# A change to a kernel

A Trainium2 kernel in Tile. Each change is traced through the code before it is run; then its result is given, and at the end why.

## The inputs

From the reference program:

~~~python
D_MODEL = 1024
BATCH = 1
SEQ = 1024
DEPTH = 1
A_HEADS = 8
A_HEAD_DIM = 64
A_QK = A_HEADS * 2 * A_HEAD_DIM
A_V = A_HEADS * 2 * A_HEAD_DIM
Q_BLOCK = 128
M_HEADS = 4
M_INNER = D_MODEL
M_HEAD_DIM = M_INNER // M_HEADS
CONV_WIDTH = 4
CHUNK = 64
NUM_BUCKETS = 32
MAX_DISTANCE = 128
D_FF = 4 * D_MODEL
N_IN = 2 * A_QK + A_V + 4 * M_INNER + 2 * M_HEADS + 2 * D_MODEL
EPS = 1e-6
kernel_name = "hybrid_diffattn_mlstm_gated_block"
_drawn_inputs = setup_inputs
def setup_inputs(seed: int = 0) -> dict:
    key = jax.random.key(seed)
    ks = jax.random.split(key, 24)
    nrm = lambda k, shape, sc: jax.random.normal(k, shape, jnp.float32) * sc
    gain = lambda k, shape: 1.0 + 0.02 * jax.random.normal(k, shape, jnp.float32)
    return {
        "x": nrm(ks[0], (BATCH, SEQ, D_MODEL), 1.0),
        "c": nrm(ks[1], (BATCH, D_MODEL), 1.0),
        "w_ada": nrm(ks[2], (DEPTH, D_MODEL, 6 * D_MODEL), 0.5 * D_MODEL ** -0.5),
        "b_ada": nrm(ks[3], (DEPTH, 6 * D_MODEL), 0.02),
        "norm_mix_g": gain(ks[4], (DEPTH, D_MODEL)),
        "norm_ffn_g": gain(ks[5], (DEPTH, D_MODEL)),
        "w_in": nrm(ks[6], (DEPTH, D_MODEL, N_IN), D_MODEL ** -0.5),
        "b_igate": nrm(ks[7], (DEPTH, M_HEADS), 0.1),
        "b_fgate": jnp.linspace(3.0, 6.0, M_HEADS, dtype=jnp.float32)[None, :] + nrm(ks[8], (DEPTH, M_HEADS), 0.1),
        "qn_g": gain(ks[9], (DEPTH, A_HEAD_DIM)),
        "kn_g": gain(ks[10], (DEPTH, A_HEAD_DIM)),
        "lam_qk": nrm(ks[11], (DEPTH, 4, A_HEAD_DIM), 0.1),
        "subln_g": gain(ks[12], (DEPTH, 2 * A_HEAD_DIM)),
        "rel_table": nrm(ks[13], (NUM_BUCKETS, A_HEADS), 0.5),
        "conv_w": nrm(ks[14], (DEPTH, CONV_WIDTH, 2 * M_INNER), CONV_WIDTH ** -0.5),
        "conv_b": nrm(ks[15], (DEPTH, 2 * M_INNER), 0.02),
        "mhn_g": gain(ks[16], (DEPTH, M_HEAD_DIM)),
        "w_a": nrm(ks[17], (DEPTH, A_V, D_MODEL), A_V ** -0.5),
        "w_m": nrm(ks[18], (DEPTH, M_INNER, D_MODEL), M_INNER ** -0.5),
        "w_out": nrm(ks[19], (DEPTH, D_MODEL, D_MODEL), D_MODEL ** -0.5),
        "w_ff1": nrm(ks[20], (DEPTH, D_MODEL, D_FF), D_MODEL ** -0.5),
        "w_ff2": nrm(ks[21], (DEPTH, D_FF, D_MODEL), D_FF ** -0.5),
    }
def setup_inputs(seed=0):
    import zlib
    import numpy as np
    out = dict(_drawn_inputs(seed))
    spreads = {}
    factors = {'norm_mix_g': 8.0,
     'norm_ffn_g': 6.206,
     'b_igate': 64.0,
     'qn_g': 8.0,
     'kn_g': 8.0,
     'lam_qk': 6.873,
     'subln_g': 32.024,
     'rel_table': 2.852,
     'conv_b': 64.0,
     'mhn_g': 34.288}
    for name, (base, spread) in spreads.items():
        noise = np.random.default_rng([zlib.crc32(name.encode()), seed]).standard_normal(out[name].shape)
        drawn = base * np.exp(spread * noise) if base else spread * noise
        out[name] = __import__('jax').numpy.asarray(drawn.astype(out[name].dtype))
    for name, factor in factors.items():
        out[name] = (out[name] * factor).astype(out[name].dtype)
    return out
~~~

## The kernel

This version passes the check below. Parts that the changes do not touch are left out, as marked.

~~~python
import math
from contextlib import ExitStack
import concourse.bass as bass
import concourse.tile as tile
from concourse import mybir
from concourse._compat import with_exitstack
F32 = mybir.dt.float32
F32R = mybir.dt.float32r
BF16 = mybir.dt.bfloat16
AF = mybir.ActivationFunctionType
ALU = mybir.AluOpType
AX = mybir.AxisListType
PSUM = bass.MemoryType.PSUM
DRAM = bass.MemoryType.DRAM
P = 128
S = 1024
D = 1024
NT = S // P
KT = D // P
AH = 8
MH = 4
# ... lines 22 to 37 left out
):
# ... lines 39 to 41 left out
    cp = ctx.enter_context(tc.tile_pool(name="cp", bufs=1))
    dp = ctx.enter_context(tc.tile_pool(name="dp", bufs=1, space=DRAM))
    wp = ctx.enter_context(tc.tile_pool(name="wp", bufs=2))
# ... lines 45 to 48 left out
    def wt(tag, shape, name, dt=F32):
        return sp.tile(shape, dt, name=name, tag=tag, bufs=BUFS[tag])
# ... lines 51 to 58 left out
    mv_d = dp.tile([S, D], F32, name="mv_d")
# ... lines 60 to 100 left out
    emn = cp.tile([P, NT, MH], F32, name="emn")
    wk = cp.tile([P, 3, 2, MH], F32, name="wk")
    at = cp.tile([P, 3, 2, MH], F32, name="at")
    dec = cp.tile([P, 2, MH], F32, name="dec")
    turn = [0]
    def split_lo(dst, src, hi, pool=None):
# ... lines 107 to 109 left out
        return (nc.gpsimd if pool else nc.vector).tensor_tensor(dst, src, hi.bitcast(F32), op=ALU.subtract)
    def load_w(parts, n, pool=None, factor=None):
        hi = wp.tile([P, 2048], F32R, name="w_hi", tag="wh")
        lo = wp.tile([P, 2048], F32R, name="w_lo", tag="wl")
        for q, (src, sel) in enumerate(parts):
            st = wp.tile([P, 1024], F32, name="w_st", tag="ws", bufs=2)
            m = src.shape[1]
            nc.sync.dma_start(st.rearrange("p (n c) -> p n c", n=m), src)
            sv = st.rearrange("p (n c) -> p n c", n=m)
# ... lines 119 to 133 left out
    class ActX:
        def __init__(self, name):
            self.t = [[xp.tile([P, 4, S], F32R, name=f"{name}{r}{i}", tag="x") for i in range(2)] for r in range(2)]
        def at(self, k, t0, n):
            return tuple(self.t[r][k // 4][:, k % 4, t0:t0 + n] for r in range(2))
    class ActY:
# ... lines 140 to 142 left out
        def at(self, k, t0, n):
            return self.h[k][:, t0:t0 + n], self.l[k][:, t0:t0 + n]
# ... lines 145 to 150 left out
    def next_w(more=True):
        ahead()
        w = plan.pop(0)[0]
        if more:
# ... lines 155 to 160 left out
    def proj_feat(a, w, o, c0, t0, n=512):
        for k in range(KT):
            bh, bl = a.at(k, t0, n)
            mm3(o, w[0][:, k, c0:c0 + P], w[1][:, k, c0:c0 + P], bh, bl, k == 0, k == KT - 1)
    def feat_steps(a, get_w, c0, t0, tag, out):
        box = []
        def step(q):
            if not q:
                box.append(bank(tag, "ps"))
            w = get_w()
            for k in range(q * KT // 2, (q + 1) * KT // 2):
                bh, bl = a.at(k, t0, 512)
                mm3(box[0], w[0][:, k, c0:c0 + P], w[1][:, k, c0:c0 + P], bh, bl, k == 0, k == KT - 1)
            if q == 2 - 1:
                out(box[0])
        return [lambda q=q: step(q) for q in range(2)]
    def tok_steps(a, get_w, j, tag, out):
        box = []
        def step(t, q):
            if not box:
                box.append(bank(tag, "ps"))
            w = get_w()
            for k in range(q * KT // 1, (q + 1) * KT // 1):
                ah, al = a.at(k, (j + t) * P, P)
                mm3(box[0][:, t * 256:(t + 1) * 256], ah, al, w[0][:, k, :], w[1][:, k, :], k == 0, k == KT - 1)
            if t and q == 1 - 1:
                out(box[0])
        return [lambda t=t, q=q: step(t, q) for t in range(2) for q in range(1)]
    def once(load):
        box = []
        def get():
            if not box:
                box.append(load())
            return box[0]
        return get
    def rsqrt(dst, src, n, scale):
        nc.vector.tensor_scalar(dst, src, scale, EPS, op0=ALU.mult, op1=ALU.add)
        nc.gpsimd.tensor_tensor(dst, dst, nhalf[:, 0:n], op=ALU.pow)
    def rsqrt_newton(dst, src, n, scale):
        nt = cp.tile([P, 2, 16], F32, name="nt", tag="nt", bufs=2)
        aa, tt = nt[:, 0, 0:n], nt[:, 1, 0:n]
        nc.vector.tensor_scalar(aa, src, scale, EPS, op0=ALU.mult, op1=ALU.add)
        nc.scalar.activation(dst, aa, AF.Ln)
        nc.scalar.activation(dst, dst, AF.Exp, scale=-0.5)
        nc.vector.tensor_tensor(tt, dst, dst, op=ALU.mult)
        nc.vector.scalar_tensor_tensor(tt, tt, -0.5, aa, op0=ALU.mult, op1=ALU.mult)
        nc.vector.scalar_tensor_tensor(dst, tt, 1.5, dst, op0=ALU.add, op1=ALU.mult)
    def run(steps):
        for f in steps:
            f()
    def weave(main, filler):
        done = 0
        for i, f in enumerate(main):
            f()
            want = (i + 1) * len(filler) // len(main)
            run(filler[done:want])
            done = want
    load = [0.0, 0.0]
    def busy(n):
        load[0] += n
    def passed(n):
        load[:] = [max(0.0, v - n) for v in load]
    def pick(pool=None, n=1):
        if pool is None:
            pool = load[1] + 3 * n < load[0] + n
        load[int(pool)] += 3 * n if pool else n
# ... lines 227 to 231 left out
    def parts(dst, src, pool=None, n=1):
        nc.scalar.activation(dst[0], src, AF.Copy)
        split_lo(dst[1], src, dst[0], pick(pool, n))
    def mm_block(ps, a, b, first):
        for k in range(4):
            (ah, al), (bh, bl) = a(k), b(k)
            for r, (p, q) in enumerate(((ah, bh), (ah, bl), (al, bh))):
# ... lines 239 to 243 left out
    def ws_tile():
        return wp.tile([P, 1024], F32, name="w_st", tag="ws", bufs=2)
    def w_tile():
        wturn[0] += 1
        return wp.tile([P, 2048], F32R, name="w_op", tag="wh" if wturn[0] % 2 else "wl")
    B = {}
    class Group:
# ... lines 251 to 264 left out
        def load_first(self):
            st = ws_tile().rearrange("p (k c) -> p k c", k=KT)
            nc.sync.dma_start(st, self.w[:, self.cs[0]:self.cs[0] + P].rearrange("(k p) c -> p k c", p=P))
            t = w_tile().rearrange("p (s r k c) -> p s r k c", s=2, r=2, k=4)
            for s in range(2):
                self.operand(1 + s, t[:, s], st[:, s * 4:s * 4 + 4, :])
# ... lines 271 to 274 left out
        def load(self):
            st, n, (c0, c1) = [], self.n, self.cs
            for q in range(2):
                w = self.w[q * 512:(q + 1) * 512]
                if n == P:
                    v = self.raw().rearrange("p (k c) -> p k c", k=4)
                    vs = [v[:, :, 0:P], v[:, :, P:2 * P]]
                    if c1 == c0 + P:
                        nc.sync.dma_start(v, w[:, c0:c0 + 256].rearrange("(k p) c -> p k c", p=P))
                        st.append(vs)
                        continue
                else:
                    vs = [self.raw().rearrange("p (k c) -> p k c", k=4) for _ in range(2)]
                for v, c in zip(vs, (c0, c1)):
                    nc.sync.dma_start(v, w[:, c:c + n].rearrange("(k p) c -> p k c", p=P))
                st.append(vs)
            self.st = st
        def weights(self, order):
            (a11, a21), (a12, a22) = self.st
            n, p = self.n // P, self.pool
            for q, i in enumerate(order):
                if n == 2:
                    t = w_tile().rearrange("p (r k c) -> p r k c", r=2, k=4)
                else:
                    if q % 2 == 0:
                        t2 = w_tile().rearrange("p (s r k c) -> p s r k c", s=2, r=2, k=4)
                    t = t2[:, q % 2]
                src = {1: a11, 2: a12, 4: a22, 5: a21, 6: a11, 3: a12, 7: None}[i]
                if i == 7:
                    src = self.s3()
                    sub(src, a11, a21, *p, n=n)
                elif i == 5:
                    add(a21, a21, a22, *p, n=n)
                elif i == 6:
                    sub(a11, a21, a11, *p, n=n)
                elif i == 3:
                    sub(a12, a12, a11, *p, n=n)
                self.operand(i, t, src)
        def s3(self):
            return wt("f", [P, 4, P], "s3")
        def p1(self):
# ... lines 316 to 320 left out
        def p2(self):
# ... lines 322 to 324 left out
        def p7(self):
# ... lines 326 to 330 left out
        def p5(self):
# ... lines 332 to 335 left out
        def p6(self):
# ... lines 337 to 341 left out
        def p3(self):
            for n in self.ns:
                self.prod(3, n, self.pb[n], False)
                self.out(0, 1, n, self.pb[n], self.m1[n], None)
        def p4(self):
# ... lines 347 to 356 stand in the diff
    nc.vector.tensor_scalar(th, th, 0.5, 0.5, op0=ALU.mult, op1=ALU.add)
    nc.vector.tensor_tensor(cond, ccol, th, op=ALU.mult)
    ssx = cp.tile([P, NT], F32, name="ssx")
    shg = cp.tile([P, 2, KT], F32, name="shg")
    gsc = cp.tile([P, KT], F32, name="gsc")
# ... lines 362 to 373 left out
    def x_turn(j):
        xt = xs.pop(j)
# ... lines 376 to 379 left out
    def x_out(j):
        for q, tp in enumerate(tps.pop(j)):
# ... lines 382 to 402 left out
    def modulate(q):
# ... lines 404 to 416 left out
        def step(n):
            m, k = n // 2, n % 2 * 2
            v = xT[q][m][:, k:k + 2, :]
            for i in range(2):
                kk = q * 4 + k + i
                vi, g, b = v[:, i, :], gsc[:, kk:kk + 1], shg[:, 0, kk:kk + 1]
                if q:
                    pin(nc.vector.tensor_scalar(vi, vi, g, b, op0=ALU.mult, op1=ALU.add))
                else:
                    pin(nc.scalar.activation(vi, vi, AF.Identity, bias=b, scale=g))
            hh, hl = (hT.t[r][q][:, k:k + 2, m * 256:(m + 1) * 256] for r in range(2))
            pin(nc.scalar.activation(hh, v, AF.Copy))
            run(rest[-1:])
            rest.append(lambda: pin(split_lo(hl, v, hh, n % 2 > 0)))
            if n == 7:
                run(rest[-1:])
        return [lambda n=n: step(n) for n in range(8)]
    gb = cp.tile([P, 8], F32, name="gb")
    def first_unit(wgs):
        w = next_w(False)
        ops = [bank("mm" if jj < 2 else "pa", "ops") for jj in range(4)]
        gps = [bank("pb", "gps") for _ in range(2)]
# ... lines 439 to 463 left out
    def out_gate(ps, h, g, into=None):
# ... lines 465 to 468 left out
        nc.sync.dma_start(tok_rows(mo_d, h * 256, g), mo.rearrange("p (t c) -> p t c", t=2))
    def tok_rows(d, c0, g):
        return d[g * 256:(g + 1) * 256, c0:c0 + 256].rearrange("(t p) c -> p t c", p=P)
# ... lines 472 to 474 left out
            nc.scalar.copy(gs[:, i * 512:(i + 1) * 512], gps[i][0:16, :])
        nc.sync.dma_start(gs_d, gs)
    def ml_gates():
# ... lines 478 to 483 stand in the diff
        tv = tp[:, 0:128].rearrange("p (t r) -> p t r", r=16)
        nc.vector.tensor_tensor(z, tv[:, :, 0:8], gb.unsqueeze(1).to_broadcast([P, NT, 8]), op=ALU.add)
        nc.vector.tensor_tensor(z, tv[:, :, 8:16], z, op=ALU.add)
        zf = z[:, :, 4:8]
        lcol = cp.tile([P, NT, MH], F32, name="lcol")
# ... lines 489 to 493 left out
        rep = wt("f", [P, NT, 2, 8, MH], "rep")
        for r, v in enumerate((lcol, cold)):
            nc.vector.tensor_copy(rep[:, :, r, :, :], v.unsqueeze(2).to_broadcast([P, NT, 8, MH]))
# ... lines 497 to 502 stand in the diff
                nc.tensor.transpose(
                    tp[0:64, t * P:(t + 1) * P], rep[:, q * 4 + t, :, :, :].rearrange("p r i h -> p (r i h)"), ident
                )
# ... lines 506 to 510 left out
        nc.sync.dma_start(k0, k_rows[0])
        nc.sync.dma_start(k1, k_rows[1])
        zf = wt("v", [32, S], "zf")
        nc.vector.tensor_tensor(zf, lf, k0, op=ALU.mult)
# ... lines 515 to 520 stand in the diff
        mcol = wt("f", [P, NT, MH], "mcol")
        nc.vector.tensor_copy(mcol, tp[:, 0:256].rearrange("p (t r) -> p t r", r=32)[:, :, 0:4])
        nc.vector.tensor_scalar(emn, mcol, -1.0, 88.0, op0=ALU.mult, op1=ALU.min)
# ... lines 524 to 526 left out
        for q, (m, v) in enumerate(((tri_le, lcol), (ones, lcol), (end_row, mcol))):
            nc.tensor.matmul(lps[:, q * 32:(q + 1) * 32], lhsT=m, rhs=flat(v), start=True, stop=True)
        ll = wt("f", [P, 3, NT, MH], "ll")
# ... lines 530 to 542 left out
        for v in (wk, at, dec):
            nc.scalar.activation(v, v, AF.Exp)
    def ada_unit(u):
# ... lines 546 to 557 stand in the diff
                    if kk == 0:
                        nc.vector.tensor_scalar(ac, stv[:, k, :], cond[:, 0:1], None, op0=ALU.mult)
                    else:
                        nc.vector.scalar_tensor_tensor(
                            ac, stv[:, k, :], cond[:, kk:kk + 1], ac, op0=ALU.mult, op1=ALU.add
                        )
        def total():
            ac = box[0]
            ps = bank("pa", "adp")
            if u < 4 or u >= 12:
                nc.tensor.matmul(ps[:, 0:256], lhsT=ones, rhs=ac, start=True, stop=True)
# ... lines 569 to 573 left out
            else:
                for t in range(2):
                    nc.tensor.matmul(
                        ps[:, 2 * t:2 * t + 2], lhsT=ac[:, t * P:(t + 1) * P], rhs=ones[:, 0:2], start=True, stop=True
# ... lines 578 to 583 left out
        return gather, total
    def gate_unit(i):
        dst = (sga_d, sgm_d)[i // 4]
        f = (i % 4) * 256
        get_w = once(next_w)
# ... lines 589 to 595 stand in the diff
        ), [])
    class Conv(Group):
        def __init__(self, i, h):
# ... lines 599 to 610 left out
        def conv(self, t):
            ch, u = self.ch + t, crow[t]
            scl = (0.5, 0.5 / 16.0)[self.i]
            ac = wt("b", [P, S], "cv")
            nc.scalar.activation(ac, u, AF.Identity, bias=cvb[:, ch:ch + 1], scale=cvw[:, 3, ch:ch + 1])
            for s in range(1, 4):
                nc.vector.scalar_tensor_tensor(
                    ac[:, s:S], u[:, 0:S - s], cvw[:, 3 - s, ch:ch + 1], ac[:, s:S], op0=ALU.mult, op1=ALU.add
                )
            nc.scalar.activation(u, ac, AF.Tanh, scale=0.5 / scl)
            nc.vector.scalar_tensor_tensor(ac, u, 1.0, ac, op0=ALU.add, op1=ALU.mult)
            busy(8)
            nc.sync.dma_start(mq_d[ch * P:(ch + 1) * P, :], ac)
    class Tok(Group):
        def __init__(self, *what):
# ... lines 626 to 632 stand in the diff
        def s3(self):
            return cr[0].rearrange("p (k c) -> p k c", k=4)
        def out(self, t, hf, n, a, b, into):
            (kind, h), g = self.what[t], hf * 2 + n
            c = into
            if b is not None:
                if c is None:
                    c = wt("f", [P, 512], "c")
                add(c, a, b, None if (t, hf) == (1, 1) else False)
            if kind == "o":
                if c is None:
                    c = wt("f", [P, 512], "c")
                    out_gate(a, h, g, c)
                else:
                    out_gate(c, h, g, c)
                return
            if c is None:
                c = wt("f", [P, 512], "c")
                nc.scalar.activation(c, a, AF.Copy)
            nc.sync.dma_start(tok_rows(mv_d if kind == "v" else av_d, h * 256, g), c.rearrange("p (t c) -> p t c", t=2))
    def ml_in(h, hd):
        def half(hf):
            if hf == 0:
                hd.update(qk={}, kc=[wt("b", [P, S], "kc") for _ in range(2)], v=[], o=[])
                for t in range(2):
                    nc.sync.dma_start(hd["kc"][t], mq_d[D + (h * 2 + t) * P:D + (h * 2 + t + 1) * P, :])
            ts_ = slice(hf * 512, hf * 512 + 512)
            q = wt("u", [P, 2, 512], "qr")
            nc.sync.dma_start(q, mq_d[h * 256:(h + 1) * 256, ts_].rearrange("(t p) s -> p t s", p=P))
            for i in (1, 0):
                for t in range(2):
# ... lines 664 to 671 stand in the diff
            nc.gpsimd.memset(vt[:, :, 1, 256:258].bitcast(F32), 0.0)
            hd["v"].append(vt)
            mo = wt("m", [P, 2, 256], "mo")
            nc.sync.dma_start(mo, tok_rows(mo_d, h * 256, g))
            hd["o"].append(mo)
# ... lines 677 to 683 stand in the diff
                bass.AP(
                    tensor=ea_d.tensor, offset=ea_d.offset + (g * 8 + h) * S + g * 256,
# ... lines 686 to 691 stand in the diff
                    blk, blk, pattern=[[1, P]], compare_op=ALU.is_ge, fill=NEG, base=0, channel_multiplier=-1
                )
# ... lines 694 to 699 stand in the diff
                ss = slice((g % 2 * 2 + b) * P, (g % 2 * 2 + b + 1) * P)
                for k in range(2):
                    q, kk = hd["qk"][0, k, g // 2], hd["qk"][1, k, g // 2]
                    mm3(st[:, b * 256:(b + 1) * 256], kk[:, 0, ss], kk[:, 1, ss], q[:, 0, tg], q[:, 1, tg], k == 0, k == 1)
            exf = ex.rearrange("p b t -> p (b t)")
            nc.vector.tensor_tensor(exf, st, exf, op=ALU.mult)
            sw = wt("e", [P, 2, 512], "sw", F32R)
            nc.scalar.activation(sw[:, 0, :], exf, AF.Copy)
            nc.vector.tensor_tensor(sw[:, 1, :], exf, sw[:, 0, :].bitcast(F32), op=ALU.subtract)
            state["sw", g] = sw
        def sums(g):
            nums = state["num", g] = [bank("pb", "num") for _ in range(2)]
            sw = state.pop(("sw", g))
            for b in range(2):
                v = hd["v"][g]
# ... lines 715 to 720 left out
        def keys(g):
            tp = bank("pb", "tp")
            for b in range(2):
                for t in range(2):
                    o = (b * 2 + t) * P
                    nc.tensor.transpose(tp[:, o:o + P], hd["kc"][t][:, (2 * g + b) * P:(2 * g + b + 1) * P], ident)
            kt = state["kt", g] = wt("e", [P, 2, 2, 256], "kt", F32R)
# ... lines 728 to 733 left out
        def carry(g):
            kt = state.pop(("kt", g))
            cps = [bank("pa", "cps") for _ in range(2)]
            for k in range(2):
                ks = slice(k * P, (k + 1) * P)
                for b in range(2):
                    mm3(
                        cps[k][:, 0:258], kt[:, 0, b, ks], kt[:, 1, b, ks], hd["v"][g][:, b, 0, :],
                        hd["v"][g][:, b, 1, :],
                        b == 0, b == 1,
                    )
            if g == 0:
                state["cm"] = wt("f", [P, 2, 258], "cm")
            cm = state["cm"]
# ... lines 748 to 754 left out
            ch = state["ch", g + 1] = wt("e", [P, 2, 2, 258], "ch", F32R)
            nc.scalar.activation(ch[:, 0], cm, AF.Copy)
            nc.vector.tensor_tensor(ch[:, 1], cm, ch[:, 0].bitcast(F32), op=ALU.subtract)
        def inter(g):
            ch = state.pop(("ch", g))
            it = state["it", g] = wt("f", [P, 2, 258], "it")
            for tt in range(2):
                ts_ = slice(g % 2 * 256 + tt * P, g % 2 * 256 + (tt + 1) * P)
                ps = bank("pa", "ips")
                for k in range(2):
                    q = hd["qk"][0, k, g // 2]
                    mm3(ps[:, 0:258], q[:, 0, ts_], q[:, 1, ts_], ch[:, 0, k, :], ch[:, 1, k, :], k == 0, k == 1)
                nc.scalar.activation(it[:, tt, :], ps[:, 0:258], AF.Copy, scale=at[:, g - 1, tt, h:h + 1])
# ... lines 768 to 774 stand in the diff
                num = nums[tt][:, 0:258]
                if g:
                    nc.vector.tensor_tensor(it[:, tt, :], num, it[:, tt, :], op=ALU.add)
                    num = it[:, tt, :]
                dn = cp.tile([P, 1], F32, name="dn", tag="dn", bufs=2)
# ... lines 780 to 783 left out
                nc.vector.tensor_scalar(hs[:, tt, :], num[:, 0:256], dn, None, op0=ALU.mult)
                nc.scalar.activation(nums[tt][:, 256:512], hs[:, tt, :], AF.Square, accum_out=ssh[:, tt:tt + 1])
            rsqrt(ssh, ssh, 2, 1.0 / 256)
            state["hs", g] = (hs, ssh)
        def finish(g):
            hs, ssh = state.pop(("hs", g))
            for tt in range(2):
                nc.vector.scalar_tensor_tensor(
                    hs[:, tt, :], hs[:, tt, :], ssh[:, tt:tt + 1], hd["o"][g][:, tt, :], op0=ALU.mult, op1=ALU.mult
                )
            tp = bank("pa", "tp")
            for k in range(2):
                for tt in range(2):
# ... lines 797 to 822 stand in the diff
        nc.vector.scalar_tensor_tensor(gsf, shf[:, 1, :], 1.0, gffn, op0=ALU.add, op1=ALU.mult)
        lamt = wt("f", [P, 256], "lamt")
        nc.sync.dma_start(lamt, bass.AP(tensor=lam_qk.tensor, offset=lam_qk.offset, ap=[[0, P], [1, 256]]))
        lv = lamt.rearrange("p (a b d) -> p a b d", a=2, b=2)
        nc.vector.tensor_tensor(lv[:, :, 0, :], lv[:, :, 0, :], lv[:, :, 1, :], op=ALU.mult)
        lsum = cp.tile([P, 2], F32, name="lsum")
        nc.vector.tensor_reduce(lsum, lv[:, :, 0, :], axis=AX.X, op=ALU.add)
# ... lines 830 to 833 left out
        relt = cp.tile([32, AH], F32, name="relt")
# ... lines 835 to 846 left out
    def at_qk(h, hd):
        get_w = once(next_w)
        hd["raw"] = {}
        def out(ps, hf, jj):
            if jj == 0:
                hd["raw"][hf] = wt("u", [P, 4, 256], "raw")
            nc.scalar.copy(hd["raw"][hf][:, jj * 2:jj * 2 + 2, :], ps.rearrange("p (t c) -> p t c", t=2))
        return sum((
# ... lines 855 to 857 left out
    def at_v(h, vts):
        w = []
        def read(g):
            vr = wt("f", [P, 2, 256], "vr")
            nc.sync.dma_start(vr, tok_rows(av_d, h * P, g))
            vt = wt("v", [P, 4, 2, P], "va", F32R)
            parts((vt[:, :, 0, :], vt[:, :, 1, :]), vr.rearrange("p t (a d) -> p (t a) d", a=2))
            vts.append(vt)
        if h // 2 in (0,):
            return [lambda g=g: read(g) for g in range(4)]
        def step(jj):
            if not w:
                w.append(next_w())
            ps = bank("mm", "vps")
            for t in range(2):
                proj_tok(hT, w[0], ps[:, t * 256:(t + 1) * 256], jj * 2 + t)
            vt = wt("v", [P, 4, 2, P], "va", F32R)
            psv = ps.rearrange("p (a d) -> p a d", a=4)
            nc.scalar.activation(vt[:, :, 0, :], psv, AF.Copy)
            nc.vector.tensor_tensor(vt[:, :, 1, :], psv, vt[:, :, 0, :].bitcast(F32), op=ALU.subtract)
            vts.append(vt)
        return [lambda jj=jj: step(jj) for jj in range(4)]
    def at_prep(h, hd):
        hd["q"] = {}
        def norm(hf):
            if hf == 0:
                hd["k"] = [wt("r", [P, S], "kb", F32R) for _ in range(2)]
                bs = hd["bs"] = wt("b", [P, S], "bs")
# ... lines 886 to 888 left out
            raw = hd["raw"][hf]
            sq = wt("e", [P, 4, 256], "sq")
            nc.scalar.activation(sq, raw, AF.Square)
            rr = cp.tile([P, 16], F32, name="rr", tag="rr", bufs=2)
            nc.vector.tensor_reduce(rr, sq.rearrange("p t (g d) -> p (t g) d", d=64), axis=AX.X, op=ALU.add)
# ... lines 894 to 896 left out
        def turn_(hf, i):
            if i == 0:
                hd["q"][hf] = [wt("r", [P, 2, 512], "qe", F32R) for _ in range(2)]
            qe, kb = hd["q"][hf], hd["k"]
            ts_ = slice(hf * 512, hf * 512 + 512)
            tp = bank("pb", "tp")
            for t in range(4):
                nc.tensor.transpose(tp[:, t * P:(t + 1) * P], hd["raw"][hf][:, t, i * P:(i + 1) * P], ident)
# ... lines 905 to 917 left out
        return [
            lambda: norm(0), lambda: norm(1), lambda: turn_(0, 0), lambda: turn_(0, 1), lambda: turn_(1, 0),
            lambda: turn_(1, 1),
        ]
    def at_core(h, hd, vts):
        state = {}
        def soft(qi):
            hf, q4 = qi // 4, qi % 4
            n = (qi + 1) * P
            mneg = cp.tile([P, 4], F32, name="mneg", tag="mneg", bufs=3)
            ssum = cp.tile([P, 4], F32, name="ssum", tag="ssum", bufs=3)
            es = []
            for e in range(2):
                ee = wt("e", [P, S], "ee")
                step = 512 if n % 512 in (0, 256, 384) or n < 512 else n // 2
                for c0 in range(0, n, step):
                    w = min(step, n - c0)
                    lg = bank("pa", "lg")
                    for r in range(2):
                        nc.tensor.matmul(
                            lg[:, 0:max(256, w)], lhsT=hd["q"][hf][e][:, r, q4 * P:(q4 + 1) * P],
                            rhs=hd["k"][e][:, c0:c0 + max(256, w)], start=r == 0, stop=r == 1,
# ... lines 940 to 942 left out
                    nc.vector.tensor_tensor_reduce(
                        ee[:, c0:c0 + w], lg[:, 0:w], hd["bs"][:, n - c0 - w:n - c0][:, ::-1], -0.125, first,
# ... lines 945 to 949 left out
                es.append(ee)
# ... lines 951 to 957 left out
            state[qi] = (es[0], ssum)
        def turn_p(qi):
            pe = state[qi][0]
            state["pt", qi] = []
            for g in range((qi + 4) // 4):
# ... lines 963 to 973 left out
                state["pt", qi].append((pth, ptl))
        def sums(qi):
            hf, q4 = qi // 4, qi % 4
            if q4 == 0:
                state["y", hf] = (wt("m", [P, 4, P], "yt"), cp.tile([P, 4], F32, name="ssy", tag="ssy", bufs=2))
            yt, ssy = state["y", hf]
            _, ssum = state.pop(qi)
            pts = state.pop(("pt", qi))
# ... lines 982 to 997 left out
        def finish(hf):
            yt, _ = state.pop(("y", hf))
# ... lines 1000 to 1002 left out
            yo = wt("m", [P, 512], "ya")
            nc.scalar.activation(yo, tp, AF.Copy, scale=subg)
            nc.gpsimd.dma_start(ya_d[h * P:(h + 1) * P, hf * 512:(hf + 1) * 512], yo)
        steps = []
        for n in range(8 + 1):
            if n < 8:
                steps.append(lambda qi=n: soft(qi))
            if 0 <= n - 1 < 8:
                steps.append(lambda qi=n - 1: turn_p(qi))
            if n >= 1:
                steps.append(lambda qi=n - 1: sums(qi))
            if n == 5:
                steps.append(lambda: finish(0))
        return steps, [lambda: finish(1)]
    def reload(a, src, pool=None):
        def step(t0, k):
            st = wp.tile([P, 2, 512], F32, name="w_st", tag="ws", bufs=2)
            nc.sync.dma_start(st, src[k * P:(k + 2) * P, t0:t0 + 512].rearrange("(k p) t -> p k t", p=P))
            for i in range(2):
                ah, al = a.at(k + i, t0, 512)
                nc.scalar.activation(ah, st[:, i, :], AF.Copy)
                split_lo(al, st[:, i, :], ah, pool)
        return [lambda t0=t0, k=k: step(t0, k) for t0 in (0, 512) for k in range(0, KT, 2)]
    def gated(src, f0, t0):
        sg = wt("f", [P, 512], "sg")
        nc.sync.dma_start(sg, src[f0:f0 + P, t0:t0 + 512])
        nc.scalar.activation(sg, sg, AF.Tanh, scale=0.5)
        def out(ps):
            nc.vector.scalar_tensor_tensor(sg, sg, 1.0, ps, op0=ALU.add, op1=ALU.mult)
            return sg
        return out
    def m_unit(ym, u):
        get_w = once(next_w)
        def part(t, t0):
            f0 = u * 256 + t * P
            box = []
            steps = feat_steps(
                ym, get_w, t * P, t0, "mm",
                lambda ps: nc.gpsimd.dma_start(mb_d[f0:f0 + P, t0:t0 + 512], box[0](ps)),
            )
            def start():
                box.append(gated(sgm_d, f0, t0))
                steps[0]()
            return [start] + steps[1:]
        return sum((part(t, t0) for t0 in (0, 512) for t in range(2)), [])
    def cols(c0, pool=None):
        plan.append(lambda: load_cols(w_in[0], c0, pool))
    def gate_cols(i):
        cols((C_GA, C_GM)[i // 4] + (i % 4) * 256, True)
    def qk_cols(h):
        srcs = [
# ... lines 1054 to 1063 stand in the diff
            cols(C_AV + h * P, True)
        if h + 1 < AH:
            qk_cols(h + 1)
        if h in AT_GATES:
            gate_cols(AT_GATES[h])
    for u in range(4):
        plan.append(lambda u=u: load_cols(w_m[0], u * 256, True))
    ada = [ada_unit(u) for u in range(16)]
    for j in range(NT + 3):
# ... lines 1073 to 1082 left out
        if j == 2:
# ... lines 1084 to 1096 left out
            for i, g in enumerate((b_igate, b_fgate)):
# ... lines 1098 to 1101 left out
    weave(modulate(0), [lambda j=j: load_mod(1, j) for j in range(NT)])
# ... lines 1103 to 1106 left out
    run(later)
# ... lines 1108 to 1117 left out
    def right(i, tags):
# ... lines 1119 to 1121 left out
        for m in range(2):
            if i == 7:
                srcs.append(wt("b", [P, 4, 256], "t3"))
# ... lines 1125 to 1139 left out
    half(1)
    gate_rows(gps)
    right(6, "rrrr")
# ... lines 1143 to 1155 stand in the diff
            nc.sync.dma_start(qg[hf * 64:(hf + 1) * 64, i:i + 1], g.rearrange("o d -> d o"))
# ... lines 1157 to 1179 stand in the diff
            first, vals = nxt
    vts = []
    run(at_v(0, vts) + late + at_prep(0, heads[0]))
    late = []
    for h in range(AH):
        core, nlate = at_core(h, heads[h], vts)
        filler = list(late)
        if h + 1 < AH:
            filler += at_qk(h + 1, heads[h + 1])
            if h in AT_GATES:
                filler += gate_unit(AT_GATES[h])
            filler += at_prep(h + 1, heads[h + 1])
        else:
            ym = ActX("ym")
            units = sum((m_unit(ym, u) for u in range(4)), [])
            filler += reload(ym, ym_d, True) + units[0:12 * 2]
        weave(core, filler)
        late = nlate
        if h % 2 and h + 1 < AH:
            vts = []
            run(at_v(h + 1, vts))
    class Chunks:
        def __init__(self, xs):
# ... lines 1203 to 1207 left out
            self.t = [self.t_set() for _ in range(2)]
            self.sets = 0
        def t_set(self):
            ts = [
                wp.tile([P, 2048], F32R, name="t_op", tag=t).rearrange("p (k r c) -> p k r c", k=2, r=2)
# ... lines 1213 to 1217 left out
        def prep(self):
# ... lines 1219 to 1222 left out
            i, order, left, right, _ = self.jobs[n]
# ... lines 1224 to 1269 left out
        def run(self):
            i, order, _, _, out = self.jobs[self.n]
            s, t = self.s[self.n % 2], self.t[self.n % 2]
            self.n += 1
            if i in (1, 5, 6, 7):
                tags = ("pb", "pb", "pb", "pa") if self.sets % 2 else ("mm", "mm", "pa", "pa")
                self.sets += 1
                bs = [bank(b, "cps") for b in tags]
                if i != 6:
                    setattr(self, {1: "p2", 5: "p3", 7: "p4"}[i], bs)
            else:
                bs = getattr(self, f"p{i}")
            for j in range(4):
                mm_block(bs[j], lambda k: tuple(v[:, j * P:(j + 1) * P] for v in s(k)), t, i in (1, 5, 6, 7))
                out(i, j, bs[j])
                passed(4.3)
# ... lines 1286 to 1291 left out
    def fetch(tag, name, src, ks, then=None):
        ts = []
        for k in ks:
# ... lines 1295 to 1298 left out
            ts.append(t)
        return ts
    run(late)
    raw_l = [wt("r", [P, D], "wa") for _ in range(8)]
    raw_r = [wt("v" if k // 4 else "e", [P, S], "yar") for k in range(8)]
    for k in range(8):
        nc.sync.dma_start(raw_l[k], w_a[0][k * P:(k + 1) * P, :])
        nc.sync.dma_start(raw_r[k], ya_d[k * P:(k + 1) * P, :])
    rest = units[12 * 2:]
# ... lines 1308 to 1313 stand in the diff
    nc.vector.tensor_scalar(gta, gta, 0.5, None, op0=ALU.mult)
    def behind(t):
        nc.vector.tensor_tensor(t, t, gta, op=ALU.mult)
        busy(2)
    def merge(dst, c, f0, t0):
        mb = wt("m", [P, 512], "mb")
        nc.sync.dma_start(mb, mb_d[f0:f0 + P, t0:t0 + 512])
        sg = gated(sga_d, f0, t0)(c)
        busy(1)
        add(dst, sg, mb)
# ... lines 1324 to 1347 left out
    run(rest[4:])
    for n in range(7):
# ... lines 1350 to 1352 left out
        ch.run()
        if n == 5:
            wo += fetch("v", "wo", w_out[0], range(4, 8), behind)
            xr = fetch("r", "xr", x2, range(8))
            ssq = cp.tile([P, NT, 2], F32, name="ssq")
            ssf = cp.tile([P, NT], F32, name="ssf")
# ... lines 1359 to 1361 left out
            def rms(j):
# ... lines 1363 to 1365 left out
                nc.vector.tensor_reduce(ssf[:, js], ssq[:, js, :], axis=AX.X, op=ALU.add)
# ... lines 1367 to 1404 left out
    def norm_feat(js, act, dst):
        def feat(k):
            tp = bank("pb", "tp")
            for t, j in enumerate(js):
                nc.tensor.transpose(tp[:, t * P:(t + 1) * P], xr[j][:, k * P:(k + 1) * P], ident)
            g, b = gsf[:, k:k + 1], shf[:, 0, k:k + 1]
            if k in act:
                nc.scalar.activation(dst(k), tp, AF.Identity, bias=b, scale=g)
            else:
                nc.vector.tensor_scalar(dst(k), tp, g, b, op0=ALU.mult, op1=ALU.add)
                busy(1.2)
        return [lambda k=k: feat(k) for k in range(KT)]
    class Ff1(Group):
        def __init__(self, g):
            super().__init__(
                w_ff1[0], (g * 256, g * 256 + P), P,
                lambda: wt("u", [P, 1024], "w_st") if g % 2 else ws_tile(), "b" if g < 4 else "m",
# ... lines 1422 to 1438 left out
    def b_tile(i, tag, n):
# ... lines 1440 to 1442 left out
        else:
            ts = [wt(tag, [P, 2, 512], f"b{n}", F32R) for _ in range(4)]
# ... lines 1445 to 1451 left out
    for n in range(7):
        ch.prep()
        ch.run()
        if n == 5:
            b_tile(1, "x", "11")
            b_tile(2, "x", "21")
            run([lambda k=k: half0(k) for k in range(8)])
    run([lambda k=k: half0(k) for k in range(8, 8)])
    g0.load_first()
    g1.load_first()
    rw = [wt("r", [P, 2, 512], "rw") for _ in range(4)]
# ... lines 1463 to 1485 left out
    def left(g, order, load=False):
        if load:
            g.load()
        g.weights(order)
    todo = dict(
        a=g0.p1, b=g1.p1, c=g2.load_first, d=g0.p2, e=g3.load_first, f=g1.p2, g=g2.p1, h=g2.p2, i=g3.p1, j=g3.p2,
        k=lambda: left(g0, (7, 5), True), l=lambda: left(g1, (7, 5), True), m=g0.p7, n=g1.p7,
# ... lines 1493 to 1498 left out
    run([todo[x] for x in "abc0d1ef23kgltihpqjmrsn"])
# ... lines 1500 to 1504 left out
    g0.p5()
    g1.p5()
    for g in (g0, g1):
        g.weights((6, 3))
# ... lines 1509 to 1511 left out
    run([g0.p6, g1.p6, g0.p3, g1.p3])
    for g in (g0, g1):
        g.weights((4,))
    run([g0.p4, g1.p4])
    for g in groups[2:]:
        g.load()
        if g in (g2, g3):
            g.weights((7, 5, 6, 3, 4))
            run([g.p7, g.p5, g.p6, g.p3, g.p4])
        elif g is not groups[-1]:
            g.weights((1, 7, 2, 5, 6, 3, 4))
            run([g.p1, g.p7, g.p2, g.p5, g.p6, g.p3, g.p4])
        else:
            g.weights((1, 7, 2, 5, 6, 3, 4))
            run([g.p1, g.p7, g.p2, g.p5, g.p6, g.p3, g.p4])
    NC = DFF // 1024
    acc = [xp.tile([P, 2, 4, 512], F32, name=f"acc{n}", tag="x") for n in range(3)]
    au, aa, av, ab, ac = (acc[n // 2][:, n % 2] for n in range(5))
    for q, t0, c0 in ((aa, 0, 0), (ab, 0, 512), (ac, 512, 0), (av, 512, 512)):
        nc.sync.dma_start(q, xn_d[t0:t0 + 512, c0:c0 + 512].rearrange("(t p) c -> p t c", p=P))
    gtf = wp.tile([P, D], F32, name="gtf", tag="ws", bufs=2)
    nc.sync.dma_start(gtf, gt_d[1])
    def out_f(c, i, j, ps):
        d = {1: au, 7: av, 2: aa, 4: ac, 5: av, 6: au, 3: ab}[i]
# ... lines 1536 to 1540 left out
        if last:
            for q in {4: (ac,), 5: (av, ab)}.get(i, ()):
                add(q[:, j], q[:, j], au[:, j])
            if i == 6:
                for q in (ac, av, ab):
                    add(q[:, j], ps, q[:, j], False)
            for q, t0, c0 in {2: ((aa, 0, 0),), 6: ((ac, 4, 0), (av, 4, 512)), 3: ((ab, 0, 512),)}.get(i, ()):
                nc.sync.dma_start(out2[(t0 + j) * P:(t0 + j + 1) * P, c0:c0 + 512], q[:, j])
    ch = Chunks(xp.tile([P, 4, 2, 512], F32R, name="s_op", tag="x"))
    def fetch_ff2(c):
        wf, at_ = [], []
        for k in range(8):
# ... lines 1553 to 1557 left out
            wf.append(w)
# ... lines 1559 to 1589 left out
def kernel(**inputs):
# ... lines 1591 to 1598 left out
    for name, a in {**given, **_constants()}.items():
        arrays[f"in_{name}_dram"] = a
        args.append(nc.dram_tensor(f"in_{name}_dram", a.shape, _mybir.dt.from_np(a.dtype), kind="ExternalInput").ap())
    for i, (shape, dtype) in enumerate(_OUTS):
        dt = _mybir.dt.from_np(_np.dtype(dtype))
        args.append(nc.dram_tensor(f"out_{i}_dram", shape, dt, kind="ExternalOutput").ap())
# ... lines 1605 to 1609 left out
~~~

## The check

Each version is built for the chip and then run in the instruction-level simulator with its race detector on. The run must end, and the outputs must be finite and agree with the reference within bounds. A version can fail by a data race, a semaphore race, a deadlock, NaN or inf, wrong values, a read of memory that it has not written, or a refusal by the build. The simulator fills memory that was never written with NaN and refuses most reads of bytes that still belong to an earlier tile. Tile gives a tile its slot at its first write; tiles of one tag take their slots in the order in which the code first writes them, while other ready work may be reordered; a deadlock over slots is found when the kernel is built.

## Change 1, to the kernel above

~~~diff
--- before.py
+++ after.py
@@ -347,10 +347,10 @@
             for n in self.ns:
                 self.prod(4, n, self.pc[n], False)
                 self.out(1, 0, n, self.pc[n], self.m1[n], self.m1[n])
-        def all(self):
+        def all(self, filler=()):
             self.load()
             self.weights((1, 7, 2, 5, 6, 3, 4))
-            run([self.p1, self.p7, self.p2, self.p5, self.p6, self.p3, self.p4])
+            weave([self.p1, self.p7, self.p2, self.p5, self.p6, self.p3, self.p4], filler)
     hT = ActX("hT")
     th = cp.tile([P, KT], F32, name="th")
     nc.scalar.activation(th, ccol, AF.Tanh, scale=0.5)
@@ -478,6 +478,7 @@
         z = wt("f", [P, NT, 8], "z")
         gs = wt("b", [16, S], "gs")
         nc.sync.dma_start(gs, gs_d)
+        yield
         tp = bank("pa", "tp")
         for t in range(NT):
             nc.tensor.transpose(tp[:, t * 16:(t + 1) * 16], gs[:, t * P:(t + 1) * P], ident[0:16, 0:16])
@@ -497,6 +498,7 @@
         lf = wt("v", [32, S], "lf")
         zi = wt("v", [32, S], "zi")
         mt = wt("v", [32, S], "mt")
+        yield
         for q in range(2):
             tp = bank("pb", "tp")
             for t in range(4):
@@ -515,6 +517,7 @@
         nc.vector.tensor_tensor_scan(zf, k1, zf, 0.0, op0=ALU.mult, op1=ALU.add)
         nc.vector.tensor_tensor(zf, zf, mt, op=ALU.subtract)
         nc.sync.dma_start(ea_d, zf)
+        yield
         tp = bank("pb", "tp")
         for t in range(NT):
             nc.tensor.transpose(tp[:, t * 32:(t + 1) * 32], mt[:, t * P:(t + 1) * P], ident[0:32, 0:32])
@@ -546,12 +549,11 @@
         c0 = 2048 + u * 256
         box = []
         def gather():
-            ac = cp.tile([P, 256], F32, name="ac", tag="ac", bufs=1)
+            ac = wt("f", [P, 256], "ac")
             box.append(ac)
             src = w_ada[0][:, c0:c0 + 256].rearrange("(k p) c -> p k c", p=P)
             for q in range(2):
-                st = wp.tile([P, 1024], F32, name="w_st", tag="ws", bufs=2)
-                stv = st.rearrange("p (k c) -> p k c", k=4)
+                stv = cr[1].rearrange("p (k c) -> p k c", k=4)
                 nc.sync.dma_start(stv, src[:, q * 4:q * 4 + 4, :])
                 for k in range(4):
                     kk = q * 4 + k
@@ -589,7 +591,7 @@
         def out(ps, t, t0):
             sg = wt("f", [P, 512], "sg")
             nc.scalar.copy(sg, ps)
-            nc.gpsimd.dma_start(dst[f + t * P:f + (t + 1) * P, t0:t0 + 512], sg)
+            nc.sync.dma_start(dst[f + t * P:f + (t + 1) * P, t0:t0 + 512], sg)
         return sum((
             feat_steps(hT, get_w, t * P, t0, "mm", lambda ps, t=t, t0=t0: out(ps, t, t0))
             for t in range(2) for t0 in (0, 512)
@@ -626,7 +628,7 @@
             cols = {"v": C_MV, "o": C_MO, "a": C_AV}
             self.what, self.n_raw = what, 0
             super().__init__(w_in[0], [cols[w] + h * 256 for w, h in what], 2 * P, self.raw_tile)
-        pool = (None, True,)[1:]
+        pool = (None,)[1:]
         def raw_tile(self):
             self.n_raw += 1
             return ws_tile() if self.n_raw < 3 else wt("b", [P, 1024], "w_st")
@@ -664,8 +666,12 @@
                     d = hd["qk"][i, t, hf] = wt("r", [P, 2, 512], "qk", F32R)
                     parts((d[:, 0, :], d[:, 1, :]), hd["kc"][t][:, ts_] if i else q[:, t, :])
         def vals(g):
-            vr = wt("f", [P, 2, 256], "vr")
-            nc.sync.dma_start(vr, tok_rows(mv_d, h * 256, g))
+            if g % 2 == 0:
+                hd["vr"] = wt("u", [P, 2, 2, 256], "vr")
+                nc.sync.dma_start(
+                    hd["vr"], mv_d[g * 256:(g + 2) * 256, h * 256:(h + 1) * 256].rearrange("(g t p) c -> p g t c", p=P, t=2)
+                )
+            vr = hd["vr"][:, g % 2]
             vt = wt("v", [P, 2, 2, 258], "vt", F32R)
             parts((vt[:, :, 0, 0:256], vt[:, :, 1, 0:256]), vr)
             nc.gpsimd.memset(vt[:, :, 0, 256:258].bitcast(F32), 1.0)
@@ -677,7 +683,7 @@
         return half, vals
     def ml_core(h, hd, more):
         state = {}
-        def weights(g):
+        def pre(g):
             ex = wt("f", [P, 2, 256], "ex")
             nc.sync.dma_start(
                 ex,
@@ -686,6 +692,7 @@
                     ap=[[0, P], [4 * S, 2], [1, 256]],
                 ),
             )
+            state["ex", g] = ex
             for b in range(2):
                 blk = ex[:, b, b * P:(b + 1) * P]
                 nc.gpsimd.affine_select(
@@ -694,6 +701,8 @@
                 nc.scalar.activation(blk, blk, AF.Exp, bias=cold[:, 2 * g + b, h:h + 1])
             nc.scalar.activation(ex[:, 0, P:256], ex[:, 0, P:256], AF.Exp, bias=colo[:, 2 * g, h:h + 1])
             nc.gpsimd.memset(ex[:, 1, 0:P], 0.0)
+        def weights(g):
+            ex = state.pop(("ex", g))
             st = bank("pa", "st")
             tg = slice(g % 2 * 256, g % 2 * 256 + 256)
             for b in range(2):
@@ -768,7 +777,7 @@
         def norm(g):
             nums = state.pop(("num", g))
             it = state.pop(("it", g)) if g else None
-            hs = wt("f", [P, 2, 256], "hs")
+            hs = it[:, :, 0:256] if g else wt("f", [P, 2, 256], "hs")
             ssh = cp.tile([P, 2], F32, name="ssh", tag="ssh", bufs=2)
             for tt in range(2):
                 j = 2 * g + tt
@@ -797,26 +806,23 @@
                     nc.tensor.transpose(
                         tp[:, k * 256 + tt * P:k * 256 + (tt + 1) * P], hs[:, tt, k * P:(k + 1) * P], ident
                     )
-            yo = wt("f", [P, 2, 256], "yo")
+            yo = hs
             for k in range(2):
                 nc.scalar.activation(yo[:, k, :], tp[:, k * 256:(k + 1) * 256], AF.Copy, scale=mhg[:, k:k + 1])
-            nc.gpsimd.dma_start(
+            nc.sync.dma_start(
                 ym_d[h * 256:(h + 1) * 256, g * 256:(g + 1) * 256].rearrange("(k p) t -> p k t", p=P), yo
             )
         def step(f, g):
             return lambda: f(g)
-        steps = [step(keys, 0), step(weights, 0), step(carry, 0), step(sums, 0)]
-        for g in range(1, 4):
-            steps.append(step(weights, g))
-            if g < 3:
-                steps.append(step(keys, g))
-            steps += [step(norm, g - 1), step(inter, g)]
-            if g < 3:
-                steps.append(step(carry, g))
-            steps += [step(sums, g), step(finish, g - 1)]
-            if g == 2 and more:
-                steps += [lambda: more[0](0), lambda: more[1](0), lambda: more[1](1)]
-        steps.append(step(norm, 3))
+        fs = dict(P=pre, K=keys, W=weights, C=carry, S=sums, N=norm, I=inter, F=finish)
+        steps = []
+        for w in "P0 K0 W0 P1 C0 W1 K1 S0 P2 N0 I1 C1 W2 S1 K2 F0 P3 N1 I2 C2 W3 X0 S2 X1 F1 N2 I3 X2 S3 F2 N3".split():
+            if w[0] == "X":
+                if more:
+                    i = int(w[1])
+                    steps.append((lambda: more[0](0), lambda: more[1](0), lambda: more[1](1))[i])
+            else:
+                steps.append(step(fs[w[0]], int(w[1])))
         return steps, [step(finish, 3)]
     def at_start():
         tc.keep_in_program_order(nc.scalar.preload_act_table_set("natural_log_exp_and_others"))
@@ -1054,10 +1060,10 @@
             w_in[0][:, c0 + h * P:c0 + (h + 1) * P].rearrange("(k p) c -> p k c", p=P) for c0 in (C_AQ, C_AK)
         ]
         plan.append(lambda: load_w([(srcs[q], lambda v, q=q: v[:, :, q * P:(q + 1) * P]) for q in range(2)], KT, True))
-    AT_GATES = {0: 4, 2: 5, 4: 6, 6: 7}
+    AT_GATES = {2: 5, 4: 6, 6: 7}
     cols(C_MO)
-    for h in range(MH):
-        gate_cols(h)
+    for i in range(MH + 1):
+        gate_cols(i)
     qk_cols(0)
     for h in range(AH):
         if h % 2 == 0 and h // 2 not in (0,):
@@ -1143,13 +1149,20 @@
     right(4, "rruu")
     cr = [wt("r", [P, S], "crow") for _ in range(2)]
     crow = cr
+    toks = ((("v", 0), ("v", 1)), (("v", 2), ("v", 3)), (("o", 1), ("o", 2)), (("o", 3), ("a", 0)))
+    extra = [[] for _ in range(7 * len(toks))]
+    na = 0
+    while na < 16 and na * 2 + 6 < len(extra):
+        extra[na * 2].append(ada[na][0])
+        extra[na * 2 + 6].append(ada[na][1])
+        na += 1
+    extra = [lambda v=v: run(v) for v in extra]
+    for q, what in enumerate(toks):
+        Tok(*what).all(extra[q * 7:q * 7 + 7])
     for h in range(MH):
         for i in range(2):
             Conv(i, h).all()
-    for what in ((("v", 0), ("v", 1)), (("v", 2), ("v", 3)), (("o", 1), ("o", 2)), (("o", 3), ("a", 0))):
-        Tok(*what).all()
     ahead()
-    ml_gates()
     qg = cp.tile([P, 2], F32, name="qg")
     for i, g in enumerate((qn_g, kn_g)):
         for hf in range(2):
@@ -1157,23 +1170,31 @@
     late = []
     heads = [dict() for _ in range(AH)]
     mls = [dict() for _ in range(MH)]
+    mg = ml_gates()
+    units = sum((gate_unit(i) for i in range(1)), [])
+    for i in range(len(units)):
+        if i in (0,1,3,5):
+            next(mg, None)
+        units[i]()
+    for _ in mg:
+        pass
     first, vals = ml_in(0, mls[0])
     first(0)
     vals(0)
     vals(1)
     for h in range(MH):
-        a = ada[4 * h:4 * h + 4]
         first(1)
         vals(2)
         vals(3)
         nxt = ml_in(h + 1, mls[h + 1]) if h < MH - 1 else None
         core, nlate = ml_core(h, mls[h], nxt)
-        filler = late + gate_unit(h)
+        filler = late + gate_unit(h + 1)
+        if na + h < 16:
+            n = len(filler)
+            filler.insert(n // 3, ada[na + h][0])
+            filler.insert(n * 2 // 3, ada[na + h][1])
         if h == MH - 1:
             filler += [at_start] + at_qk(0, heads[0])
-        for u in range(4):
-            filler.insert((2 * u + 1) * len(filler) // 8, a[u][0])
-            filler.insert((2 * u + 2) * len(filler) // 8, a[u][1])
         weave(core, filler)
         late = nlate
         if nxt:
@@ -1308,6 +1329,7 @@
     run(rest[0:4])
     mgs = [xp.tile([P, 2, 4, 512], F32, name=f"mg{n}", tag="x") for n in range(3)]
     (m11, m21), (m12, m22), (u1, u2) = ((t[:, 0], t[:, 1]) for t in mgs)
+    load[:] = [0.0, 0.0]
     ch = Chunks(xp.tile([P, 4, 2, 512], F32R, name="s_op", tag="x"))
     gta = wp.tile([P, D], F32, name="gta", tag="ws", bufs=2)
     nc.sync.dma_start(gta, gt_d[0])
~~~

### Trace

1. The diff, hunk by hunk:
 - `all(self, filler=())`: weaves seven product steps with a filler.
 - `ml_gates`: three `yield` lines make it a generator. Tiles `z`, `gs`, `lf`, `zi`, `mt`; banks `pa`, `pb`.
 - `ada_unit.gather`: `ac` moves to tag `f`, staging moves from `ws` to `cr[1]`.
 - `gate_unit.out`: store moves from gpsimd to sync.
 - `Tok.pool`: `(None, True,)[1:]` becomes `(None,)[1:]`.
 - `vals`: one load per two `g`, tag `u`.
 - `ml_core`: `weights` split into `pre` and `weights`; `hs` aliases `it`; `yo` aliases `hs`; step order is now a string.
 - `AT_GATES` and plan: five gate column loads before `qk_cols(0)`.
 - Main program: Tok before Conv, ada units spread over Tok, `ml_gates` interleaved with `gate_unit(0)`, one ada unit per head.
 - `load[:] = [0.0, 0.0]` before `Chunks`.

2. Filler in `all`. `weave` has 7 main steps and 7 fillers, so `want = (i + 1) * 7 // 7`, one filler after each product. `extra[q * 7:q * 7 + 7]` covers 0..27 for q = 0..3. Conv passes an empty filler, so `want` is 0. Closed by the slice bounds.

3. Generator. `mg = ml_gates()` runs nothing until `next`. The gate unit has 4 `feat_steps` lists of 2, so 8 steps; `next` comes at i = 0, 1, 3, 5. Three yields give four segments, and the fourth `next` ends the body. The results `emn`, `wk`, `at`, `dec`, and `ea_d` through `nc.sync.dma_start(ea_d, zf)`, are traced before `core`. Closed by `for _ in mg: pass` standing before `ml_in(0, ...)`.

4. `pick` with `Tok.pool`. `(None,)[1:]` is `()`, so `sub(src, a11, a21, *p, n=n)` passes no pool argument. The bodies of `add` and `sub` are left out; `parts` and `pick` default to None. In `out`, the pool argument is still explicit. Nothing printed is broken.

5. `vals`. g = 0 loads rows 0..511 into `[P, 2, 2, 256]`: row `(g t p)` is g*256 + t*128 + p, the same rows as `tok_rows(mv_d, h * 256, g)`. g = 1 uses `hd["vr"][:, 1]`. g = 2 loads rows 512..1023. At X0..X1 the next head uses only g = 0, 1, then the main loop calls 2, 3. Closed by `if g % 2 == 0`.

6. Plan order. `cols(C_MO)`, then gates 0..4, then `qk_cols(0)`. Consumption: `gate_unit(0)` beside `ml_gates`, then `gate_unit(h + 1)` for h = 0..3, which is 1..4, then `at_qk(0)`. Attention consumes 5, 6, 7 at h = 2, 4, 6 and the plan appends them at the same places. Gate 4 is no longer wanted at h = 0. The counts agree.

7. `ml_core` order. P0 K0 W0 P1 C0 W1 K1 S0 P2 N0 I1 C1 W2 S1 K2 F0 P3 N1 I2 C2 W3 X0 S2 X1 F1 N2 I3 X2 S3 F2 N3. Is any state popped before it is set? `ex` 1 is set by P1 before W1; `kt` 1 by K1 before C1; `ch` 1 by C0 before I1; `sw` 2 by W2 before S2; `num` 0 by S0 before N0; `it` 1 by I1 before N1. C1 updates `cm` after `ch` 1 was copied from it. The late-bound `i` in the X entries is used when indexing the tuple, not inside the lambdas. Closed.

8. Aliases. With `hs = it[:, :, 0:256]`, `num = it[:, tt, :]` and `dn` comes from column 256, outside the alias; `tensor_scalar(hs[:, tt, :], num[:, 0:256], dn, ...)` is element for element in place. For `yo = hs`, all four transposes read `hs` before the activation loop writes `yo`, and the activation reads `tp`. Tile orders that write after read. Closed.

9. `cr[1]` as staging: `[P, 1024]` viewed as 4 × 256, 4 KiB, fits. Conv writes `crow[1]` between Tok and the heads, but no ada unit runs inside Conv, and each gather writes all of `cr[1]` before reading it. Is its lifetime a danger? It now stays live until the last gather, beside eight `qk` tiles of tag `r` per head (2 × 2 × 2). In code order that makes nine tiles; `BUFS["r"]` is on a left-out line. `raw_l` shows eight `r` tiles live together, which does not settle the count. A slot deadlock is therefore possible but not shown.

10. Slots of `f`: `ac` of unit n lives from filler 2n to 2n + 6, so up to four are live, beside `c`. `BUFS["f"]` is left out as well; no verdict.

11. Ada unit count. `extra` has 7 × 4 = 28 lists. The loop runs while `na * 2 + 6 < len(extra)`: na = 0 gives 6; na = 5 gives 16; na = 10 gives 26 < 28, runs; na = 11 gives 28 < 28, false. It stops with `na` = 11, having placed units 0..10. In the heads, `if na + h < 16` places `ada[na + h]` for h = 0, 1, 2, 3: units 11, 12, 13, 14. That makes 15 units. The list is `[ada_unit(u) for u in range(16)]`, and the removed code ran `ada[4 * h:4 * h + 4]` over four heads, all 16 once. Who runs unit 15 now? No printed line does.

12. What unit 15 supplied. Its columns are c0 = 2048 + 15 × 256 = 5888..6143, the last 256 of the 6 × 1024 modulation columns, thus the FFN gate's features 768..1023. In `total` it takes `if u < 4 or u >= 12`, the broadcast branch with `lhsT=ones`. The store in that branch is left out, but the consumers are `nc.sync.dma_start(gta, gt_d[0])` and `nc.sync.dma_start(gtf, gt_d[1])`, matching units 0..3 and 12..15. So `gt_d[1]` keeps a quarter unwritten, and `gtf` loads all D columns of it. The DRAM holds the NaN fill there, and the DMA into `gtf` reads it.

13. Earlier readers: `gsf` and `shf` come from units 4..11. Unit 11 is placed in head 0 and `at_start` in head 3, so they are written. `load[:]` only steers engine choice.

14. Ranking. The missing sixteenth unit is certain on every schedule and cannot be healed by ordering. The slot question of step 9 would come first, at build, but its counts are unseen. The unwritten quarter is expected to show as NaN once the FFN gate is used; a report as a read of unwritten memory is the next likeliest form.

Verdict before the run: it produces NaN or inf (chance of passing: 4 in 100).

### Result

The version produced NaN or inf.

~~~text
NonfiniteError: gt_d_83 has 32768 nan elements, 25%
~~~

## Trying a fix

Steps 11 and 12 found it: unit 15 never runs. The 32768 NaN elements of `gt_d_83` equal 128 × 256, one unit's broadcast columns; 25% is one quarter of 128 × 1024, likely `gt_d[1]`. Shortening the offset to 5 admits unit 11, leaving exactly 12..15 for the heads.

~~~diff
--- before.py
+++ after.py
@@ -1153,7 +1153,7 @@
     extra = [[] for _ in range(7 * len(toks))]
     na = 0
-    while na < 16 and na * 2 + 6 < len(extra):
+    while na < 16 and na * 2 + 5 < len(extra):
         extra[na * 2].append(ada[na][0])
-        extra[na * 2 + 6].append(ada[na][1])
+        extra[na * 2 + 5].append(ada[na][1])
         na += 1
     extra = [lambda v=v: run(v) for v in extra]
~~~

Unit 11 now totals in the last list, 11 × 2 + 5 = 27 of 28, so `na` ends at 12 and the four heads run 12..15. At most three `ac` tiles stay live during the `Tok` groups, as before. The totals move to odd positions, which changes when they take a `pa` bank; a slot deadlock or a race hidden by the NaN remains possible, but passing is likelier. Chance of passing: 83 in 100.

The patched version passed the check.

The pass confirms that running unit 15 removes the NaN, and that moving the totals one filler place earlier brought no deadlock or race; the patched version was not run on a chip. The patch cures the fault and adds no ordering. It gives up one filler place between each `Tok`-side gather and its total. The head loop was another place to mend. That the store and the shape of `gt_d[1]` are as described is inferred, since the lines that would show them are left out.

## Why change 1 failed

Each of the 16 units must be issued once, because each supplies its own 256 columns of the modulation. The rule comes from the code: before the change, `ada[4 * h:4 * h + 4]` over four heads covered the list whatever the filler lengths were.

A chip would be harmed too (not run): the code leaves that quarter of the gate unwritten, and whatever HBM held would be used as the gate.

The trace in hindsight. Step 11 decided it and its counts hold; step 12 found the exact quarter, though the store it names rests on left-out lines.

Step 5 is false at "At X0..X1 the next head uses only g = 0, 1": X1 runs `more[1](0)` and X2 runs `more[1](1)`, so g = 1 comes at X2.

Step 10 is false at "up to four are live": `extra[6]` gets `ada[0][1]` before `ada[3][0]`, so in code order three are live.

Step 8's "column 256" and step 13's "units 4..11" also rest on left-out lines.

The slot doubts of steps 9 and 10 are settled: the failing version was built and ran as far as the NaN, and the patched version passed.

To carry over. When a fixed list of work units is redistributed over several loops, run the loop bounds by hand and count that every unit is issued once, the last one in particular. Here 11 + 4 = 15 of 16.
